# A change to a kernel

A Trainium2 kernel in raw Bass. Each change is traced through the code before it is run; then its result is given, and at the end why.

## The inputs

From the reference program:

~~~python
D_MODEL = 1024
BATCH = 1
SEQ = 256
DEPTH = 2
N_MIXERS = 2
N_GLA_LAYERS = (DEPTH + 1) // 2
N_ATTN_LAYERS = DEPTH // 2
GRID_W = 64
GLA_HEADS = 4
GLA_KEY_DIM = D_MODEL // 2
GLA_VAL_DIM = D_MODEL
GLA_DK = GLA_KEY_DIM // GLA_HEADS
GLA_DV = GLA_VAL_DIM // GLA_HEADS
GLA_GATE_RANK = 16
GLA_GATE_NORMALIZER = 16.0
GLA_CHUNK = 64
GLA_IN_DIM = 2 * GLA_KEY_DIM + 2 * GLA_VAL_DIM + 2 * GLA_GATE_RANK
ATTN_HEAD_DIM = 128
ATTN_Q_HEADS = D_MODEL // ATTN_HEAD_DIM
ATTN_KV_HEADS = 2
ATTN_GROUP = ATTN_Q_HEADS // ATTN_KV_HEADS
ATTN_QKV_DIM = (ATTN_Q_HEADS + 2 * ATTN_KV_HEADS) * ATTN_HEAD_DIM
QUERY_BLOCK = 128
ROPE_THETA = 10000.0
ROPE_PAIRS_PER_AXIS = ATTN_HEAD_DIM // 4
D_FF = 2816
CONV_WIDTH = 3
NORM_EPS = 1e-6
DEPTH_2 = 1
D_CONV = 1024
CONV_WIDTH_2 = 31
RWKV_HEAD = 64
RWKV_HEADS = D_MODEL // RWKV_HEAD
D_RWKV = RWKV_HEADS * RWKV_HEAD
DECAY_LORA = 64
AAA_LORA = 64
TS_WIDTH = 3 * D_RWKV + DECAY_LORA + AAA_LORA
RMS_EPS = 1e-6
LN_EPS = 1e-5
def setup_inputs(seed=0):
    out = dict(first_inputs(seed))
    for name, value in second_inputs(seed + 1).items():
        if name != "x":
            out[name + "_2"] = value
    return out
def setup_inputs(seed=0):
    import zlib
    import numpy as np
    out = dict(_drawn_inputs(seed))
    spreads = {}
    factors = {'norm_mix': 4.296,
     'norm_ffn': 5.729,
     'gla_b_gate_f': 2.891,
     'gla_b_gate_b': 2.954,
     'gla_norm': 8.0,
     'attn_q_norm': 23.378,
     'attn_k_norm': 28.658,
     'ffn_b_conv': 5.969,
     'ada_b_2': 8.0,
     'norm_g_2': 3.24,
     'conv_b_2': 64.0,
     'conv_ln_g_2': 64.0,
     'conv_ln_b_2': 64.0,
     'rwkv_w2_2': 64.0,
     'rwkv_a0_2': 8.0,
     'rwkv_a2_2': 3.282,
     'rwkv_k_k_2': 64.0,
     'rwkv_k_a_2': 8.0,
     'rwkv_gn_g_2': 52.12,
     'rwkv_gn_b_2': 64.0}
    for name, (base, spread) in spreads.items():
        noise = np.random.default_rng([zlib.crc32(name.encode()), seed]).standard_normal(out[name].shape)
        drawn = base * np.exp(spread * noise) if base else spread * noise
        out[name] = __import__('jax').numpy.asarray(drawn.astype(out[name].dtype))
    for name, factor in factors.items():
        out[name] = (out[name] * factor).astype(out[name].dtype)
    return out
~~~

## The kernel

This version passes the check below. Parts that the changes do not touch are left out, as marked.

~~~python
from contextlib import ExitStack
import numpy as np
import concourse.bass as bass
from concourse import mybir
F32 = mybir.dt.float32
F32R = mybir.dt.float32r
I32 = mybir.dt.int32
ALU = mybir.AluOpType
ACT = mybir.ActivationFunctionType
AX_X = mybir.AxisListType.X
P = 128
D = 1024
T = 256
KT = D // P
# ... lines 15 to 20 left out
RING = 3
BW = 256
# ... lines 23 to 27 left out
N_GIN = 0
# ... lines 29 to 31 left out
N_AOUT = N_QKV + 6
# ... lines 33 to 52 left out
NAME_AT = {_n: _item for _item, _n in PLACE.items()}
# ... lines 54 to 72 left out
NV = _at
# ... lines 74 to 81 left out
NCST = _at
def constants():
# ... lines 84 to 100 left out
    for lev in range(6):
        a, b = np.arange(P)[:, None], np.arange(64)[None, :]
        h, a = 1 << lev, a % 64
        lo, hi = (a, b) if lev == 0 else (b, a)
# ... lines 105 to 111 left out
class Chain:
    def __init__(self, eng, sem):
        self.eng, self.sem, self.n, self.turn = eng, sem, 0, None
    def done(self, ins):
        ins.then_inc(self.sem, 1)
        self.n += 1
# ... lines 118 to 120 left out
    def all(self, back=0):
        self.eng.wait_ge(self.sem, self.value(back))
    def step(self, ins):
        self.done(ins)
        self.all()
# ... lines 126 to 131 left out
def program(nc, a, out):
    with ExitStack() as ctx:
# ... lines 134 to 136 left out
        def sem(name):
            if name not in sems:
                sems[name] = ctx.enter_context(nc.semaphore(name))
            return sems[name]
        X = sb("x", [P, KT, T])
        HF = sb("hf", [P, KT, T])
        xh_at = nc.sbuf_base + -nc.sbuf_base % 32
        XP = sb("x_parts", [P, 2, KT, T], F32R)
        XH, XL = XP[:, 0, :, :], XP[:, 1, :, :]
# ... lines 146 to 149 left out
        GH, GL = GP[:, 0, :, :], GP[:, 1, :, :]
        RAW = sb("raw", [P, RING, KT, BW])
        WP = sb("w_parts", [P, 2, RING, KT, BW], F32R)
        WH, WL = WP[:, 0, :, :, :], WP[:, 1, :, :, :]
# ... lines 154 to 156 left out
        CYL, CYH = (CYP[:, part, 0:KT * T].rearrange("p (k t) -> p k t", k=KT) for part in range(2))
        CYP = CYP[:, :, 0:KT * T].rearrange("p a (k t) -> p a k t", k=KT)
        YH = nc.alloc_sbuf_tensor_at("rwkv_y_hi", [P, KT, T], F32R, offset=big_at + 8 * T * 4)[:]
# ... lines 160 to 167 left out
        WLH = nc.alloc_sbuf_tensor_at("w_lora_hi", [P, KT, P], F32R, offset=big_at + 57 * T * 4)[:]
        WLL = nc.alloc_sbuf_tensor_at("w_lora_lo", [P, KT, P], F32R, offset=big_at + 24 * T * 4)[:]
        V = sb("vecs", [P, NV])
        C = sb("consts", [P, NCST])
        U = sb("u", [P, 2, 2, T + 2])
        RS = sb("rs", [P, T])
        small = sb("small", [P, 64])
        mod = sb("mod", [P, 32])
        LNR = sb("ln_rstd_tile", [P, T])
# ... lines 177 to 179 left out
        eps_rms, eps_ln, eps_gn, half_ln = (C[:, NCST - 4 + j:NCST - 3 + j] for j in range(4))
        UPS = [ctx.enter_context(nc.psum_tensor(f"banks{2 * i}{2 * i + 1}", [P, 2, 512], F32))[:] for i in range(2)]
        PS = [UPS[i // 2][:, i % 2, :] for i in range(4)]
# ... lines 183 to 187 left out
        def vec(name, j=0, n=1):
            return V[:, COL[name] + j:COL[name] + j + n]
        ident, ones, blk = cst("ident"), cst("ones"), cst("blk")
        def big(j, n=KT):
            return BIG[:, j, 0:n, :]
        BT = BIG[:, :, :, :].rearrange("p j k t -> p (j k) t")
# ... lines 194 to 197 left out
        raw_landed = [sem(f"raw_landed{i}") for i in range(RING)]
        w_hi_ready, w_lo_ready, block_done = sem("w_hi_ready"), sem("w_lo_ready"), sem("block_done")
# ... lines 200 to 205 stand in the diff
            act.wait_ge(raw_landed[n % RING], 16 * (n // RING + 1) + 16 * i)
            if n >= RING:
                act.wait_ge(block_done, n - RING + 1 + RING * i)
            nc.scalar.activation(WH[:, n % RING, :, :], RAW[:, n % RING, :, :], ACT.Copy)\
                .then_inc(w_hi_ready, 1)
        def split_lo(eng, n, i=0):
            eng.wait_ge(w_hi_ready, n + 1 + RING * i)
            eng.tensor_tensor(WL[:, n % RING, :, :], RAW[:, n % RING, :, :],
                              WH[:, n % RING, :, :].bitcast(F32), ALU.subtract).then_inc(w_lo_ready, 1)
        def load(sp, n, src, i=0):
            if n >= RING:
                sp.wait_ge(w_lo_ready, n - RING + 1 + RING * i)
# ... lines 218 to 220 left out
            sp.dma_start(dst, src).then_inc(raw_landed[n % RING], 16)
        def split_hi_half(act, n, half):
            if half == 0:
                act.wait_ge(raw_landed[n % RING], 16 * (n // RING + 1))
                act.wait_ge(block_done, n - RING + 1)
            ks = slice(4 * half, 4 * half + 4)
            ins = nc.scalar.activation(WH[:, n % RING, ks, :], RAW[:, n % RING, ks, :], ACT.Copy)
            if half:
                ins.then_inc(w_hi_ready, 1)
        def split_lo_half(dve, n, half):
            if half == 0:
                dve.wait_ge(w_hi_ready, n + 1)
            ks = slice(4 * half, 4 * half + 4)
            ins = nc.vector.tensor_tensor(WL[:, n % RING, ks, :], RAW[:, n % RING, ks, :],
                                          WH[:, n % RING, ks, :].bitcast(F32), ALU.subtract)
            if half:
                ins.then_inc(w_lo_ready, 1)
        def cols(w, c0):
            return w[:, c0:c0 + BW].rearrange("(k p) n -> p k n", p=P)
# ... lines 240 to 247 left out
        def product(pe, n, bank, xh, xl, i=0, moving_weights=False, ready=None, between_halves=None):
# ... lines 249 to 264 left out
            last.then_inc(block_done, 1)
        def halved(pe, n, bank, i=0, ready=None):
            pe.wait_ge(w_lo_ready, n + 1 + RING * i)
# ... lines 268 to 277 left out
            last.then_inc(block_done, 1)
# ... lines 279 to 285 left out
        w_r = sb("w_r", [P, KT, 32])
        w_up = BT[:, 48:52, :].rearrange("p (d a) t -> p d (a t)", d=2)
        w_lora = BT[:, 24:28, :].rearrange("p a (b c) -> p (a b) c", c=128)
# ... lines 289 to 291 left out
        @block.sync
# ... lines 293 to 307 stand in the diff
                .then_inc(sem("late_consts_landed"), 16)
            columns(a["gla_w_in"], N_GIN + 9, 9 * BW, 3)
            columns(a["gla_w_out"], N_GOUT, 0, 4)
# ... lines 311 to 327 left out
            sp.wait_ge(sem("attn_split"), QH)
            sp.dma_start(w_lora, w_in[:, 6 * D:6 * D + P].rearrange("(k p) n -> p k n", p=P))\
                .then_inc(sem("lora_landed"), 16)
            sp.dma_start(w2a2[0:64, :], a["rwkv_w2_2"]).then_inc(sem("lora_landed"), 16)
            sp.dma_start(w2a2[64:128, :], a["rwkv_a2_2"]).then_inc(sem("lora_landed"), 16)
# ... lines 333 to 336 left out
            for n in range(N_L3, N_END):
# ... lines 338 to 340 left out
                if (name, j) == ("val", 0):
                    sp.wait_ge(sem("normed"), 20)
# ... lines 343 to 361 left out
        ATT = sb("att", [P, 2, P])
# ... lines 363 to 401 left out
        LORA, Z = RS, ATT[:, :, :].rearrange("p a t -> p (a t)")
# ... lines 403 to 407 left out
        S8 = tiles(55, 8)
        CONV = HF
        GT = sb("gate_tiles", [P, 2, 2, T])
        TAPS = 31 * KT
        CSUM = U[:, 0, :, 0:T]
# ... lines 413 to 419 left out
                .then_inc(sem("rank_landed"), 16)
# ... lines 421 to 424 left out
                    pool.dma_start(w_up[rows, d, :], a[name]).then_inc(sem("rank_landed"), 16)
# ... lines 426 to 440 left out
        def put_blocks(s, names, last=24):
# ... lines 442 to 461 left out
        for k, q in enumerate((0, 1, 3, 5, 6, 7, 9)):
# ... lines 463 to 466 left out
            put_at(q // 24 - 1, q % 24, ("taps", TAPS * k // TAP_SLOTS, TAPS * (k + 1) // TAP_SLOTS))
# ... lines 468 to 479 stand in the diff
                s = n % RING
                for m in range(2):
                    for k in range(KT):
                        if m == 0 and k % 2 == 0:
                            pe.wait_ge(sem("early_split"), 4 * i + k // 2 + 1)
                        last = three(PS[bank][:, m * T:(m + 1) * T], WH[:, s, k, m * P:(m + 1) * P],
                                     WL[:, s, k, m * P:(m + 1) * P], eh[:, k, :], el[:, k, :], k == 0, k == KT - 1)
                        if m == 0 and k % 2:
                            pe.wait_ge(sem("squares_ready"), 4 * i + k // 2 + 1)
# ... lines 489 to 491 left out
                            if k == KT - 1:
                                summed.then_inc(sem("square_sums"), 1)
                last.then_inc(block_done, 1)
# ... lines 495 to 499 left out
            def mlp(layer, n0, e0):
                g0 = layer * (FI + 1)
                def ready(k):
# ... lines 503 to 509 left out
                def down(n, s, i=0, first=False, last=False):
                    pe.wait_ge(w_lo_ready, n + 1 + RING * i)
                    wh = WH[:, n % RING, :, :].rearrange("p (k c) n -> p k (c n)", k=2)
                    wl = WL[:, n % RING, :, :].rearrange("p (k c) n -> p k (c n)", k=2)
                    for k, m in [(k, m) for ms in ((range(4), range(4, 8)) if last else (range(8),))
# ... lines 515 to 522 left out
                            nc.tensor.matmul(ps, wh[:, k, ms], GH[:, gk, :], start=start, stop=False,
                                             skip_group_check=True)
                            nc.tensor.matmul(ps, wh[:, k, ms], GL[:, gk, :], start=False, stop=False,
                                             skip_group_check=True)
                            ins = nc.tensor.matmul(ps, wl[:, k, ms], GH[:, gk, :], start=False, stop=stop,
                                                   skip_group_check=True)
                            if stop and m in (1, 3, 5):
                                ins.then_inc(sem("down_summed"), 1)
                    ins.then_inc(block_done, 1)
# ... lines 532 to 541 left out
            def start_product(n):
                eh, el = EARLY[0]
                pe.wait_ge(w_lo_ready, n + 1)
                for m in range(2):
                    ms = slice(m * P, (m + 1) * P)
                    for k in range(KT):
# ... lines 548 to 561 stand in the diff
                                         skip_group_check=True)
# ... lines 563 to 582 stand in the diff
                    last = nc.tensor.matmul(PS[4 + 2 * d + h // 2][:, (h % 2) * T:(h % 2 + 1) * T],
                                            w_up[:, d, h * P:(h + 1) * P], RANK, start=True, stop=True)
                last.then_inc(sem("gate_logits"), 1)
            start_product(N_GIN + 1)
            for j in range(2, 8):
                if j >= RING:
                    pe.wait_ge(evacuated, E_GIN + j - RING + 1)
                product(pe, N_GIN + j, bank_of(N_GIN + j), XH, XL, moving_weights=j >= 4,
                        ready=normed_tile if j == 2 else None)
# ... lines 592 to 642 left out
            def gla_gate(j, m):
                n = N_GIN + 8 + j
                if m == 0:
                    pe.wait_ge(w_lo_ready, n + 1)
# ... lines 647 to 651 left out
                if m:
                    last.then_inc(block_done, 1)
# ... lines 654 to 661 left out
            def gla_out_part(j, first, last):
                n = N_GOUT + j
                if first == 0:
                    pe.wait_ge(w_lo_ready, n + 1)
                for k in range(first, last):
                    if k % 2 == 0:
                        pe.wait_ge(sem("gla_out_split"), k // 2 + 1)
                    for m in range(2):
                        ms = slice(m * P, (m + 1) * P)
                        ps, wh, wl = PS[bank_of(n)][:, m * T:(m + 1) * T], WH[:, n % RING, k, ms], WL[:, n % RING, k, ms]
                        nc.tensor.matmul(ps, wh, GH[:, k, :], start=k == 0 and m == 0, stop=False, skip_group_check=True)
                        nc.tensor.matmul(ps, wh, GL[:, k, :], start=False, stop=False, skip_group_check=True)
                        done = nc.tensor.matmul(ps, wl, GH[:, k, :], start=False, stop=k == KT - 1,
# ... lines 675 to 681 stand in the diff
            for h in range(GH_):
                gla_gate(h, 0)
# ... lines 684 to 742 left out
            def out_part(j, pair):
                n = N_AOUT + j
                if pair == 0 and j < RING:
# ... lines 746 to 752 stand in the diff
                pe.wait_ge(sem("attn_split"), 2 * pair + 2)
                for k in (2 * pair, 2 * pair + 1):
                    for m in range(2):
                        ps = PS[bank_of(n)][:, m * T:(m + 1) * T]
                        wh, wl = (w[:, n % RING, k, m * P:(m + 1) * P] for w in (WH, WL))
                        nc.tensor.matmul(ps, wh, GH[:, k, :], start=k == 0 and m == 0, stop=False,
                                         skip_group_check=True)
                        nc.tensor.matmul(ps, wh, GL[:, k, :], start=False, stop=False, skip_group_check=True)
                        last = nc.tensor.matmul(ps, wl, GH[:, k, :], start=False, stop=k == KT - 1,
                                                skip_group_check=True)
                if pair == 3:
                    last.then_inc(block_done, 1)
            def half_of(j, m):
                n = N_QKV + j
                if m == 0:
                    pe.wait_ge(w_lo_ready, n + 1)
# ... lines 769 to 782 left out
                if m:
                    last.then_inc(block_done, 1)
# ... lines 785 to 849 left out
                            pe.wait_ge(sem("early_split"), 16 + k // 2 + 1)
# ... lines 851 to 853 left out
                            pe.wait_ge(sem("squares_ready"), 16 + k // 2 + 1)
# ... lines 855 to 858 left out
                                sums_done.then_inc(sem("square_sums"), 1)
# ... lines 860 to 881 left out
            def operands(n, m, k):
                s, ms = n % RING, slice(m * P, (m + 1) * P)
                hi, lo = {"cout": (CYH, CYL), "rout": (YH, XL), "out": (GH, GL)}.get(NAME_AT[n][0], (XH, XL))
                return (PS[bank_of(n)][:, m * T:(m + 1) * T], WH[:, s, k, ms], WL[:, s, k, ms], hi[:, k, :],
                        lo[:, k, :])
            def unit(n, u):
                if u == 0:
                    pe.wait_ge(w_lo_ready, n + 1)
# ... lines 890 to 895 left out
                if u == 7:
                    last.then_inc(block_done, 1)
            def rout_part(j, k):
                n = N_ROUT + j
                if k == 0:
                    pe.wait_ge(w_lo_ready, n + 1)
                    bank_freed(n)
                pe.wait_ge(sem("rwkv_split"), k + 1)
                for m in range(2):
                    ps, wh, wl, xh, xl = operands(n, m, k)
                    nc.tensor.matmul(ps, wh, xh, start=k == 0 and m == 0, stop=False, skip_group_check=True)
                    nc.tensor.matmul(ps, wh, xl, start=False, stop=False, skip_group_check=True)
                    last = nc.tensor.matmul(ps, wl, xh, start=False, stop=k == KT - 1, skip_group_check=True)
                if k == KT - 1:
                    last.then_inc(block_done, 1)
            def whole(n):
                for u in range(8):
# ... lines 913 to 925 stand in the diff
            def slot(s, r):
# ... lines 927 to 932 left out
                        ln(item[1])
# ... lines 934 to 940 stand in the diff
                    pe.wait_ge(sem("gn_rstd"), p - 3)
                if p >= 2:
                    pe.wait_ge(sem("y_ready"), 5 * (p - 1))
                nc.tensor.matmul(PS[2][:, 0:T], w2a2[0:64, p * P:(p + 1) * P], LORA[0:64, :],
                                 start=True, stop=True)
                nc.tensor.matmul(PS[6][:, 0:T], w2a2[64:128, p * P:(p + 1) * P], LORA[64:128, :],
# ... lines 947 to 956 left out
            def gn(p, r):
# ... lines 958 to 964 stand in the diff
                sc = SC[p % 2]
# ... lines 966 to 977 left out
                elif r == 1:
# ... lines 979 to 991 left out
                    for rows, other in ACROSS:
                        nc.tensor.matmul(PS[4][other, 0:T], ident[rows, rows], XT0[rows, :], start=True, stop=False,
                                         skip_group_check=True)
# ... lines 995 to 1031 left out
            def chain(p, r):
# ... lines 1033 to 1035 left out
                if hop == 0:
# ... lines 1037 to 1052 left out
                    if c:
                        for rows in HEADS:
                            nc.tensor.matmul(PS[7][rows, oc], ST[rows, :], kr[rows, 1, c, :], start=False, stop=False,
                                             skip_group_check=True)
# ... lines 1057 to 1064 left out
                else:
# ... lines 1066 to 1070 left out
                    if c < NC - 1:
                        for x in range(2):
                            for rows in HEADS:
                                last = nc.tensor.matmul(PS[3][rows, 128:192], TK[p % 2][rows, c, x, :],
                                                        uv[x][rows, c, :], start=x == 0, stop=x == 1,
                                                        skip_group_check=True)
# ... lines 1077 to 1129 left out
                    pe.wait_ge(sem("squares_ready"), 20 + k + 1)
                    last = nc.tensor.matmul(PS[3][:, 0:T], ones, HF[:, k, :], start=k == 0, stop=k == KT - 1)
                last.then_inc(sem("square_sums"), 1)
# ... lines 1133 to 1142 left out
        def _(act):
# ... lines 1144 to 1148 left out
            def rsqrt(dst, sums, scale, eps, name):
                ch.step(nc.scalar.activation(dst, sums, ACT.Ln, scale=scale, bias=eps))
                nc.scalar.activation(dst, dst, ACT.Exp, scale=-0.5).then_inc(sem(name), 1)
# ... lines 1152 to 1156 left out
                        .then_inc(sem("squares_ready"), 1)
# ... lines 1158 to 1169 left out
                        .then_inc(sem("squares_ready"), 1)
            def norm_split(i, last=False, then=None, modulate=False):
                logs_and_exps()
                act.wait_ge(sem("square_sums"), i + 1)
# ... lines 1174 to 1200 left out
            def mlp(layer, n0):
# ... lines 1202 to 1215 left out
                def turn(i, down_split):
# ... lines 1217 to 1220 left out
                    act.wait_ge(block_done, n0 + 2 + RING * i)
# ... lines 1222 to 1228 left out
                for m, (convolved, count) in enumerate((("gate_half", layer + 1), ("gate_convolved", g0 + FI))):
# ... lines 1230 to 1232 left out
                    nc.scalar.activation(GH[:, 2 + m, :], HID[:, m, :], ACT.Copy).then_inc(sem("hidden_hi"), 1)
                split_hi(act, n0 + 3 * FI + 1)
            logs_and_exps()
            for g in range(4):
                act.wait_ge(sem(f"x_landed{g}"), 16 if g else 32)
                nc.scalar.activation(HF[:, 2 * g:2 * g + 2, :], X[:, 2 * g:2 * g + 2, :], ACT.Square)\
                    .then_inc(sem("squares_ready"), 1)
                for k in (2 * g, 2 * g + 1):
# ... lines 1241 to 1251 stand in the diff
            def normed_hi(g):
                act.wait_ge(sem("normed"), g + 1)
# ... lines 1254 to 1265 stand in the diff
                ch.step(nc.scalar.activation(TMP8[:, ds, :], TMP8[:, ds, :], ACT.Exp, scale=-1.0))
                nc.scalar.activation(TMP8[:, ds, :], TMP8[:, ds, :], ACT.Ln, bias=1.0).then_inc(sem("softplus_ready"), 1)
            for d in range(2):
                act.wait_ge(sem("gate_logits"), d + 1)
                name = "gla_b_gate_b" if d else "gla_b_gate_f"
# ... lines 1271 to 1277 stand in the diff
                n = N_GIN + 2 + j
                act.wait_ge(evacuated, E_GIN + 2 + j)
                act.wait_ge(block_done, n + 1)
                nc.scalar.activation(K[:, 2 * j:2 * j + 2, :], PS[bank_of(n)][:, :].rearrange("p (m t) -> p m t", m=2),
                                     ACT.Copy).then_inc(evacuated, 1)
            def decays(d):
                ds = slice(4 * d, 4 * d + 4)
                act.wait_ge(sem("gla_sums_ready"), d + 1)
                nc.scalar.activation(QD[:, ds, :], HF[:, ds, :], ACT.Exp, scale=1.0 / 16).then_inc(sem("gla_exps"), 1)
                nc.scalar.activation(KI[:, ds, :], HF[:, ds, :], ACT.Exp, scale=-1.0 / 16).then_inc(sem("gla_exps"), 1)
# ... lines 1288 to 1297 left out
            for j in range(4):
                n = N_GIN + 4 + j
                act.wait_ge(block_done, n + 1)
# ... lines 1301 to 1305 left out
            def turn_taken(h):
# ... lines 1307 to 1311 left out
                nc.scalar.activation(KET[h % 2], PS[4][:, :], ACT.Copy).then_inc(sem("ket_taken"), 1)
# ... lines 1313 to 1434 left out
            act.wait_ge(raw_landed[(N_AOUT + 3) % RING], 16 * ((N_AOUT + 3) // RING + 1))
            act.wait_ge(block_done, N_AOUT + 3 - RING + 1)
            for half, ready in enumerate((half_hi_ready, w_hi_ready)):
                s, ks = (N_AOUT + 3) % RING, slice(4 * half, 4 * half + 4)
                nc.scalar.activation(WH[:, s, ks, :], RAW[:, s, ks, :], ACT.Copy).then_inc(ready, 1)
# ... lines 1440 to 1452 left out
            early(4, lambda k: mod[:, 24 + k:25 + k])
# ... lines 1454 to 1468 stand in the diff
            loaded = [""]
# ... lines 1470 to 1473 left out
            def take_block(n):
# ... lines 1475 to 1478 left out
                act.wait_ge(block_done, n + 1)
# ... lines 1480 to 1496 left out
                elif name == "val":
                    act.wait_ge(sem("zeroed"), 3)
                    nc.scalar.activation(U31[:, js, 30:], ps, ACT.Copy).then_inc(evacuated, 1)
# ... lines 1500 to 1508 left out
                elif name == "gc":
                    act.wait_ge(sem("bonus_kept"), 2 * j + 2)
                    act.wait_ge(sem("v_turned"), 2 * j + 2)
                    table(name)
# ... lines 1513 to 1530 stand in the diff
                        split_hi_half(act, item[1], item[2])
# ... lines 1532 to 1540 left out
            def rwkv_y_hi(p):
                act.wait_ge(sem("rwkv_y"), p + 1)
                nc.scalar.activation(YH[:, p, :], R_[:, p, :], ACT.Copy).then_inc(sem("rwkv_y_hi"), 1)
# ... lines 1544 to 1660 left out
                nc.scalar.activation(HF[:, k, :], XB[:, k, :], ACT.Square).then_inc(sem("squares_ready"), 1)
# ... lines 1662 to 1665 left out
            act.wait_ge(sem("square_sums"), 6)
            rsqrt(RS, PS[3][:, 0:T], 1.0 / D, eps_rms, "rstd_ready")
        @block.vector
        def _(dve):
            ch = Chain(dve, sem("dve_steps"))
            v = nc.vector
            def spread(ap, shape):
                return ap.broadcast_to(shape)
# ... lines 1674 to 1695 left out
            def early_low(i, g, w):
# ... lines 1697 to 1704 left out
                ins.then_inc(sem("early_split"), 1)
            def times_rstd(dst, bank):
                v.tensor_tensor(dst, PS[bank][:, :].rearrange("p (m t) -> p m t", m=2),
                                spread(RS.unsqueeze(1), [P, 2, T]), ALU.mult).then_inc(evacuated, 1)
            def lo(n):
                if n < N_END:
                    split_lo(dve, n)
            def lo_by_halves(n):
                for half, ready in enumerate((half_lo_ready, w_lo_ready)):
                    s, ks = n % RING, slice(4 * half, 4 * half + 4)
# ... lines 1715 to 1721 stand in the diff
                for j in range(4):
                    if j == 2:
                        early_low(early[0], 0, early[1])
                    if n0 + j + 2 == N_AOUT + 3:
                        lo_by_halves(n0 + j + 2)
                    elif lo_from <= j < 3:
                        lo(n0 + j + 2)
                    dve.wait_ge(block_done, n0 + j + 1)
                    ps = PS[bank_of(n0 + j)][:, :].rearrange("p (m t) -> p m t", m=2)
                    d = dst[:, 2 * j:2 * j + 2, :]
                    v.tensor_tensor(d, d, ps, ALU.add).then_inc(out_added, 1)
# ... lines 1733 to 1738 left out
            def first_val(n0):
                dve.wait_ge(block_done, n0 + 1)
                times_rstd(U[:, 0, :, 1:T + 1], 2)
            def mlp(layer, n0, e0, early=None):
# ... lines 1743 to 1839 left out
                for q in range(4):
                    if q < 3:
                        dve.wait_ge(sem("down_summed"), 3 * layer + q + 1)
                    else:
                        dve.wait_ge(block_done, n0 + 3 * FI)
# ... lines 1845 to 1854 left out
            for at, value in ((eps_rms, EPS), (eps_ln, LN_EPS), (eps_gn, GN_EPS), (half_ln, 0.5 * float(np.log(65536.0)))):
                ch.done(v.memset(at, value))
            ch.done(v.memset(ATT[:, :, :], 0.0))
            ch.done(v.memset(U[:, :, :, 0:1], 0.0))
            ch.step(v.memset(U[:, :, :, T + 1:T + 2], 0.0))
# ... lines 1860 to 1874 stand in the diff
                    ins = v.scalar_tensor_tensor(HF[:, k, :], X[:, k, :], vec("norm_mix", k), RS[:, :], ALU.mult, ALU.mult)
                ins.then_inc(sem("normed"), 1)
            def normed_low(g):
                gs = slice(2 * g, 2 * g + 2)
# ... lines 1879 to 1881 left out
            def queries(j):
                n = N_GIN + j
                dve.wait_ge(block_done, n + 1)
                v.scalar_tensor_tensor(Q[:, 2 * j:2 * j + 2, :], PS[bank_of(n)][:, :].rearrange("p (m t) -> p m t", m=2),
                                       float(P) ** -0.5, spread(RS.unsqueeze(1), [P, 2, T]), ALU.mult, ALU.mult)\
                    .then_inc(evacuated, 1)
            normed_pair(0)
# ... lines 1889 to 1904 stand in the diff
            def log_sums(d):
                ds = slice(4 * d, 4 * d + 4)
                dve.wait_ge(sem("softplus_ready"), d + 1)
                ch.step(v.scalar_tensor_tensor(LA[:, ds, :], LA[:, ds, :], 0.0, TMP8[:, ds, :], ALU.min, ALU.subtract))
# ... lines 1909 to 2120 left out
            def scaled(j):
                banks = ((2, 1), (4, 5))[j]
                dve.wait_ge(block_done, N_L3 + j + 1)
                for m in range(2):
                    v.tensor_copy(SHIFTED[:, 2 * j + m:2 * j + m + 1], PS[banks[m]][:, T:T + 1])
                    v.tensor_scalar(U[:, j, m, 0:1], PS[banks[m]][:, T:T + 1], -1.0, None, ALU.mult)
                    ins = v.tensor_tensor(U[:, j, m, 1:T + 1], PS[banks[m]][:, 0:T], RS, ALU.mult)
# ... lines 2128 to 2134 stand in the diff
                dve.wait_ge(evacuated, taken(N_L3 + j))
                for m in range(2):
                    ins = v.scalar_tensor_tensor(RKV[:, 8 * j + m, :], U[:, j, m, 0:T], vec("rwkv_mu_2", 8 * j + m),
                                                 RKV[:, 8 * j + m, :], ALU.mult, ALU.add)
# ... lines 2139 to 2145 stand in the diff
                .then_inc(sem("lora_steps"), 1)
            use_shifted(1)
            dve.wait_ge(sem("shifted"), 2)
            ch.done(v.memset(U[:, :, :, 0:1], 0.0))
# ... lines 2150 to 2155 left out
            def use_block(n):
# ... lines 2157 to 2168 left out
                    v.tensor_tensor(U31[:, js, 30:], U31[:, js, 30:], GT[:, j % 2, :, :], ALU.mult)\
                        .then_inc(sem("gate_applied"), 1)
# ... lines 2171 to 2177 stand in the diff
                    dve.sem_inc(sem("conv_y"), 1)
                elif name == "cout":
                    dve.wait_ge(block_done, n + 1)
                    v.tensor_tensor(GC[:, js, :], GC[:, js, :], PS[bank_of(n)][:, :].rearrange("p (m t) -> p m t", m=2),
                                    ALU.mult).then_inc(sem("cout_used"), 1)
            def rwkv_y_lo(first, last):
                dve.wait_ge(sem("rwkv_y_hi"), last)
                v.tensor_tensor(XL[:, first:last, :], R_[:, first:last, :], YH[:, first:last, :].bitcast(F32),
                                ALU.subtract).then_inc(sem("rwkv_split"), last - first)
            tap_at = []
            def taps(first, last):
                for u in range(first, last):
# ... lines 2190 to 2196 left out
                    else:
                        dve.wait_ge(sem("dve_steps"), tap_at[u - 2])
                        ins = v.scalar_tensor_tensor(CONV[:, k, :], U31[:, k, j:j + T], vec("conv_k_2", KT * j + k),
                                                     CONV[:, k, :], ALU.mult, ALU.add)
                    ch.done(ins)
# ... lines 2202 to 2208 stand in the diff
                ch.done(v.tensor_tensor(CSUM, CSUM, CONV[:, 4:6, :], ALU.add))
            def ln(step):
                if step == 1:
                    dve.wait_ge(sem("ln_sums"), 1)
# ... lines 2213 to 2230 stand in the diff
                        split_lo_half(dve, item[1], item[2])
                    elif item[0] == "use":
                        use_block(item[1])
                    elif item[0] == "conv_y_lo":
                        js = slice(2 * item[1], 2 * item[1] + 2)
# ... lines 2236 to 2419 left out
~~~

## The check

Each version is built for the chip and then run in the instruction-level simulator with its race detector on. The run must end, and the outputs must be finite and agree with the reference within bounds. A version can fail by a data race, a semaphore race, a deadlock, NaN or inf, wrong values, a read of memory that it has not written, or a refusal by the build. The simulator fills memory that was never written with NaN and refuses most reads of bytes that still belong to an earlier tile.

## Change 1, to the kernel above

~~~diff
--- before.py
+++ after.py
@@ -200,6 +200,7 @@
         evacuated = sem("evacuated")
         out_added = sem("out_added")
         consts_landed = sem("consts_landed")
+        quarter_landed = [sem(f"quarter_landed{g}") for g in range(3)] + [raw_landed[N_GIN]]
         half_hi_ready, half_lo_ready = sem("half_hi_ready"), sem("half_lo_ready")
         first_ones = LNR[:, 0:P]
         def split_hi(act, n, i=0):
@@ -293,15 +294,15 @@
         def _(sp):
             sp.dma_start(V[:, 0:KT], a["vecs"][:, 0:KT]).then_inc(sem("x_landed0"), 16)
             for g in range(4):
-                sp.dma_start(X[:, 2 * g:2 * g + 2, :], a["x"][:, 2 * g:2 * g + 2, :]).then_inc(sem(f"x_landed{g}"), 16)
-            for half, landed in enumerate((sem("first_half_landed"), raw_landed[N_GIN])):
-                ks = slice(4 * half, 4 * half + 4)
-                sp.dma_start(RAW[:, N_GIN, ks, :], cols(a["gla_w_in"], 0)[:, ks, :]).then_inc(landed, 16)
-            sp.dma_start(V[:, KT:], a["vecs"][:, KT:]).then_inc(consts_landed, 16)
+                ks = slice(2 * g, 2 * g + 2)
+                sp.dma_start(X[:, ks, :], a["x"][:, ks, :]).then_inc(sem(f"x_landed{g}"), 16)
+                sp.dma_start(RAW[:, N_GIN, ks, :], cols(a["gla_w_in"], 0)[:, ks, :]).then_inc(quarter_landed[g], 16)
             def columns(w, n0, c0, count):
                 for j in range(count):
                     load(sp, n0 + j, cols(w, c0 + j * BW))
-            columns(a["gla_w_in"], N_GIN + 1, BW, 2)
+            columns(a["gla_w_in"], N_GIN + 1, BW, 1)
+            sp.dma_start(V[:, KT:], a["vecs"][:, KT:]).then_inc(sem("vecs_landed"), 16)
+            columns(a["gla_w_in"], N_GIN + 2, 2 * BW, 1)
             sp.dma_start(C[:, 0:MIXER_CONSTS], a["consts"][:, 0:MIXER_CONSTS]).then_inc(consts_landed, 16)
             columns(a["gla_w_in"], N_GIN + 3, 3 * BW, 6)
             sp.dma_start(C[:, MIXER_CONSTS:NCST - 4], a["consts"][:, MIXER_CONSTS:NCST - 4])\
@@ -468,12 +469,13 @@
         put(4, 10, ("three_pairs",))
         @block.tensor
         def _(pe):
-            def sums(i, ones=ones):
-                for g in range(4):
-                    pe.wait_ge(sem("squares_ready"), 4 * i + g + 1)
-                    for k in (2 * g, 2 * g + 1):
-                        last = nc.tensor.matmul(PS[3][:, 0:T], ones, HF[:, k, :], start=k == 0, stop=k == KT - 1)
-                last.then_inc(sem("square_sums"), 1)
+            def first_sums(g):
+                pe.wait_ge(sem("squares_ready"), g + 1)
+                for k in (2 * g, 2 * g + 1):
+                    last = nc.tensor.matmul(PS[3][:, 0:T], first_ones, HF[:, k, :], start=k == 0, stop=k == KT - 1,
+                                            skip_group_check=True)
+                if g == 3:
+                    last.then_inc(sem("square_sums"), 1)
             def early_product(i, n, bank):
                 eh, el = EARLY[i]
                 pe.wait_ge(w_lo_ready, n + 1)
@@ -548,14 +550,15 @@
                         last = three(PS[bank_of(n)][:, m * T:(m + 1) * T], WH[:, n % RING, k, ms],
                                      WL[:, n % RING, k, ms], eh[:, k, :], el[:, k, :], k == 0, k == KT - 1)
                 last.then_inc(block_done, 1)
-            def first_product():
+            def first_quarter(g):
                 eh, el = EARLY[0]
                 s, bank = N_GIN % RING, bank_of(N_GIN)
-                for k in range(KT):
-                    if k == 0:
-                        pe.wait_ge(half_lo_ready, 1)
-                    elif k == KT // 2:
-                        pe.wait_ge(w_lo_ready, N_GIN + 1)
+                pe.wait_ge(sem("early_split"), g + 1)
+                if g < 3:
+                    pe.wait_ge(half_lo_ready, g + 1)
+                else:
+                    pe.wait_ge(w_lo_ready, N_GIN + 1)
+                for k in (2 * g, 2 * g + 1):
                     for m in range(2):
                         ms, ps = slice(m * P, (m + 1) * P), PS[bank][:, m * T:(m + 1) * T]
                         nc.tensor.matmul(ps, WH[:, s, k, ms], eh[:, k, :], start=k == 0 and m == 0, stop=False,
@@ -563,20 +566,23 @@
                         nc.tensor.matmul(ps, WH[:, s, k, ms], el[:, k, :], start=False, stop=False, skip_group_check=True)
                         last = nc.tensor.matmul(ps, WL[:, s, k, ms], eh[:, k, :], start=False, stop=k == KT - 1,
                                                 skip_group_check=True)
-                last.then_inc(block_done, 1)
+                if g == 3:
+                    last.then_inc(block_done, 1)
             def normed_tile(k):
                 if k % 2 == 0:
                     pe.wait_ge(sem("rms_split"), k // 2 + 1)
             pe.wait_ge(sem("zeroed"), 2)
-            sums(0, first_ones)
+            for g in range(3):
+                first_sums(g)
+                first_quarter(g)
+            first_sums(3)
             pe.wait_ge(sem("rank_on_dve"), 1)
             for k in range(KT):
                 rows = slice(32 * (k % 4), 32 * (k % 4) + 32)
                 last = nc.tensor.matmul(PS[7][rows, 0:T], w_r[:, k, :], X[:, k, :], start=k < 4, stop=k >= 4,
                                         skip_group_check=True)
             last.then_inc(sem("rank_rows"), 1)
-            pe.wait_ge(sem("early_split"), 4)
-            first_product()
+            first_quarter(3)
             pe.wait_ge(sem("rank_on_dve"), 2)
             for d in range(2):
                 for h in range(GH_):
@@ -675,7 +681,7 @@
                                                 skip_group_check=True)
                 if last == KT:
                     done.then_inc(block_done, 1)
-            pe.wait_ge(consts_landed, 32)
+            pe.wait_ge(consts_landed, 16)
             pe.wait_ge(sem("gla_decayed"), 1)
             pe.wait_ge(evacuated, E_GIN + 8)
             gla_scores(0)
@@ -746,7 +752,7 @@
                     pe.wait_ge(w_lo_ready, n + 1)
                     pe.wait_ge(evacuated, E_QKV + 4 + j)
                 elif pair == 0:
-                    pe.wait_ge(half_lo_ready, 2)
+                    pe.wait_ge(half_lo_ready, 4)
                     pe.wait_ge(out_added, 5)
                 elif pair == 2 and j == RING:
                     pe.wait_ge(w_lo_ready, n + 1)
@@ -913,13 +919,13 @@
                     unit(n, u)
             def ln(step):
                 if step == 0:
-                    pe.wait_ge(sem("conv_done"), 1)
+                    pe.wait_ge(sem("ln_on_dve"), 1)
                     pe.wait_ge(sem("gn_rstd"), 5)
                     for m in range(2):
                         last = nc.tensor.matmul(PS[2][:, 0:T], ones, CSUM[:, m, :], start=m == 0, stop=m == 1)
                     last.then_inc(sem("ln_sums"), 1)
                 if step == 3:
-                    pe.wait_ge(sem("ln_steps"), 2)
+                    pe.wait_ge(sem("ln_on_dve"), 3)
                     for m in range(2):
                         last = nc.tensor.matmul(PS[2][:, 0:T], ones, S8[:, m, :], start=m == 0, stop=m == 1)
                     last.then_inc(sem("ln_sums"), 1)
@@ -934,7 +940,7 @@
             def cols64(c):
                 return slice(c * CH, (c + 1) * CH)
             def pre_activations(p):
-                pe.wait_ge(sem("lora_ready"), 1)
+                pe.wait_ge(sem("lora_on_act"), 3)
                 if p:
                     pe.wait_ge(sem("bonus_kept"), p)
                 if p >= 4:
@@ -958,7 +964,7 @@
                 if r == 9:
                     pe.wait_ge(sem("bonus_kept"), min(8, p + 4))
                     if p >= 5:
-                        pe.wait_ge(sem("ln_rstd"), 1)
+                        pe.wait_ge(sem("ln_on_act"), 2)
                     pe.wait_ge(sem("gn_squares"), p + 1)
                     nc.tensor.matmul(PS[2][:, 0:T], blk, GNS, start=True, stop=True).then_inc(sem("gn_sums"), 1)
             def middle(p, r):
@@ -1241,11 +1247,10 @@
                     ins = nc.scalar.activation(EARLY[0][0][:, k, :], X[:, k, :], ACT.Identity,
                                                scale=vec("norm_mix", k))
                 ins.then_inc(sem("early_hi"), 1)
-            for half, (landed, ready) in enumerate(((sem("first_half_landed"), half_hi_ready),
-                                                    (raw_landed[N_GIN], w_hi_ready))):
-                ks = slice(4 * half, 4 * half + 4)
-                act.wait_ge(landed, 16)
-                nc.scalar.activation(WH[:, N_GIN, ks, :], RAW[:, N_GIN, ks, :], ACT.Copy).then_inc(ready, 1)
+                act.wait_ge(quarter_landed[g], 16)
+                ks = slice(2 * g, 2 * g + 2)
+                nc.scalar.activation(WH[:, N_GIN, ks, :], RAW[:, N_GIN, ks, :], ACT.Copy)\
+                    .then_inc(half_hi_ready if g < 3 else w_hi_ready, 1)
             act.wait_ge(sem("zeroed"), 2)
             act.wait_ge(sem("square_sums"), 1)
             rsqrt(RS, PS[3][:, 0:T], 1.0 / D, eps_rms, "rstd_ready")
@@ -1254,12 +1259,10 @@
                 nc.scalar.activation(XH[:, 2 * g:2 * g + 2, :], HF[:, 2 * g:2 * g + 2, :], ACT.Copy)\
                     .then_inc(sem("rms_hi"), 1)
             normed_hi(0)
+            split_hi(act, N_GIN + 1)
             normed_hi(1)
-            split_hi(act, N_GIN + 1)
             normed_hi(2)
-            normed_hi(3)
-            split_hi(act, N_GIN + 2)
-            act.wait_ge(consts_landed, 32)
+            act.wait_ge(sem("vecs_landed"), 16)
             def log_terms(d):
                 ds = slice(4 * d, 4 * d + 4)
                 ch.step(nc.scalar.activation(TMP8[:, ds, :], LA[:, ds, :], ACT.Abs))
@@ -1271,7 +1274,11 @@
                 for h in range(GH_):
                     last = nc.scalar.activation(LA[:, 4 * d + h, :], PS[4 + 2 * d + h // 2][:, (h % 2) * T:(h % 2 + 1) * T],
                                                 ACT.Identity, bias=vec(name, h))
-                ch.step(last)
+                ch.done(last)
+                if d == 0:
+                    split_hi(act, N_GIN + 2)
+                    normed_hi(3)
+                ch.all()
                 log_terms(d)
                 split_hi(act, N_GIN + 3 + d)
             def keys_taken(j):
@@ -1454,15 +1461,15 @@
             split_hi(act, N_L3 + 2)
             norm_split(4, modulate=True)
             act.wait_ge(sem("lora_landed"), 48)
-            nc.scalar.activation(WLH, w_lora, ACT.Copy).then_inc(sem("lora_hi"), 1)
+            nc.scalar.activation(WLH, w_lora, ACT.Copy).then_inc(sem("lora_on_act"), 1)
             take_shifted(0)
             split_hi(act, N_L3 + 3)
             take_shifted(1)
             act.wait_ge(sem("lora_rows"), 1)
-            nc.scalar.activation(Z, PS[3][:, 0:T], ACT.Copy).then_inc(sem("lora_taken"), 1)
+            nc.scalar.activation(Z, PS[3][:, 0:T], ACT.Copy).then_inc(sem("lora_on_act"), 1)
             split_hi(act, N_L3 + 4)
             act.wait_ge(sem("lora_steps"), 2)
-            nc.scalar.activation(LORA[0:64, :], LORA[0:64, :], ACT.Tanh).then_inc(sem("lora_ready"), 1)
+            nc.scalar.activation(LORA[0:64, :], LORA[0:64, :], ACT.Tanh).then_inc(sem("lora_on_act"), 1)
             def split_hi_whole(n):
                 split_hi_half(act, n, 0)
                 split_hi_half(act, n, 1)
@@ -1513,18 +1520,18 @@
                     nc.scalar.activation(GC[:, js, :], ps, ACT.Sigmoid).then_inc(evacuated, 1)
             def ln(step):
                 if step == 2:
-                    act.wait_ge(sem("ln_steps"), 1)
-                    nc.scalar.activation(S8, CONV, ACT.Square).then_inc(sem("ln_squares"), 1)
+                    act.wait_ge(sem("ln_on_dve"), 2)
+                    nc.scalar.activation(S8, CONV, ACT.Square).then_inc(sem("ln_on_act"), 1)
                 if step == 4:
                     table("log_exp")
                     act.wait_ge(sem("ln_sums"), 2)
-                    rsqrt(LNR, PS[2][:, 0:T], 1.0 / D, eps_ln, "ln_rstd")
+                    rsqrt(LNR, PS[2][:, 0:T], 1.0 / D, eps_ln, "ln_on_act")
                 if step == 6:
-                    act.wait_ge(sem("conv_normed"), 1)
+                    act.wait_ge(sem("ln_on_dve"), 4)
                     table("silu")
                     for g in range(KT):
                         ins = nc.scalar.activation(CONV[:, g, :], CONV[:, g, :], ACT.Silu, bias=vec("conv_ln_b_2", g))
-                    ins.then_inc(sem("conv_silu"), 1)
+                    ins.then_inc(sem("ln_on_act"), 1)
             def slot(s, r):
                 for item in between.get((s, r), ()):
                     if item[0] == "hi":
@@ -1715,7 +1722,7 @@
                     if half:
                         dve.wait_ge(w_hi_ready, n + 1)
                     else:
-                        dve.wait_ge(half_hi_ready, 2 if n else 1)
+                        dve.wait_ge(half_hi_ready, 4)
                     v.tensor_tensor(WL[:, s, ks, :], RAW[:, s, ks, :], WH[:, s, ks, :].bitcast(F32), ALU.subtract)\
                         .then_inc(ready, 1)
             def add_projection(n0, a0, dst, early, lo_from=0):
@@ -1860,15 +1867,21 @@
             dve.sem_inc(sem("zeroed"), 1)
             eh, el = EARLY[0]
             for g in range(4):
+                ks = slice(2 * g, 2 * g + 2)
                 dve.wait_ge(sem("early_hi"), g + 1)
                 for k in (2 * g, 2 * g + 1):
                     ins = v.scalar_tensor_tensor(el[:, k, :], X[:, k, :], vec("norm_mix", k), eh[:, k, :].bitcast(F32),
                                                  ALU.mult, ALU.subtract)
                 ins.then_inc(sem("early_split"), 1)
-            dve.wait_ge(sem("rank_landed"), 9 * 16)
-            v.tensor_tensor(w_r[:, :, :], w_r[:, :, :], spread(vec("norm_mix", 0, KT).unsqueeze(2), [P, KT, 32]),
-                            ALU.mult).then_inc(sem("rank_on_dve"), 1)
-            lo_by_halves(N_GIN)
+                if g == 3:
+                    dve.wait_ge(sem("rank_landed"), 9 * 16)
+                    v.tensor_tensor(w_r[:, :, :], w_r[:, :, :], spread(vec("norm_mix", 0, KT).unsqueeze(2), [P, KT, 32]),
+                                    ALU.mult).then_inc(sem("rank_on_dve"), 1)
+                    dve.wait_ge(w_hi_ready, N_GIN + 1)
+                else:
+                    dve.wait_ge(half_hi_ready, g + 1)
+                v.tensor_tensor(WL[:, N_GIN, ks, :], RAW[:, N_GIN, ks, :], WH[:, N_GIN, ks, :].bitcast(F32),
+                                ALU.subtract).then_inc(half_lo_ready if g < 3 else w_lo_ready, 1)
             dve.wait_ge(sem("rstd_ready"), 1)
             def normed_pair(g):
                 for k in (2 * g, 2 * g + 1):
@@ -1889,16 +1902,16 @@
             dve.wait_ge(sem("rank_rows"), 1)
             v.tensor_tensor(RANK, PS[7][:, 0:T], RS[:, :], ALU.mult).then_inc(sem("rank_on_dve"), 1)
             normed_pair(1)
+            normed_pair(2)
+            lo(N_GIN + 1)
             normed_low(0)
-            normed_pair(2)
+            normed_pair(3)
             normed_low(1)
-            normed_pair(3)
-            lo(N_GIN + 1)
+            lo(N_GIN + 2)
             queries(0)
             normed_low(2)
             normed_low(3)
-            lo(N_GIN + 2)
-            dve.wait_ge(consts_landed, 32)
+            dve.wait_ge(consts_landed, 16)
             def chunks(ap):
                 return ap.rearrange("p k (c t) -> p (k c) t", t=CH)
             shape = [P, 16, CH]
@@ -2128,7 +2141,7 @@
                 ins.then_inc(sem("first_scaled"), 1)
             norm(4, last_mix, modulate=True)
             scaled(0)
-            dve.wait_ge(sem("lora_hi"), 1)
+            dve.wait_ge(sem("lora_on_act"), 1)
             v.tensor_tensor(WLL, w_lora, WLH.bitcast(F32), ALU.subtract).then_inc(sem("lora_steps"), 1)
             scaled(1)
             def use_shifted(j):
@@ -2139,7 +2152,7 @@
                 ins.then_inc(sem("shifted"), 1)
             use_shifted(0)
             lo(N_L3 + 3)
-            dve.wait_ge(sem("lora_taken"), 1)
+            dve.wait_ge(sem("lora_on_act"), 2)
             v.tensor_tensor(LORA[:, 1:T], Z[:, 0:T - 1], Z[:, 1:T], ALU.subtract)
             ch.step(v.tensor_scalar(LORA[:, 0:1], Z[:, 0:1], -1.0, None, ALU.mult))
             v.scalar_tensor_tensor(LORA, LORA, vec("rwkv_mu_2", 24), Z, ALU.mult, ALU.add)\
@@ -2171,7 +2184,7 @@
                 elif name == "og":
                     dve.wait_ge(evacuated, taken(n))
                     if j == 0:
-                        dve.wait_ge(sem("conv_silu"), 1)
+                        dve.wait_ge(sem("ln_on_act"), 3)
                     v.tensor_tensor(CONV[:, js, :], CONV[:, js, :], GT[:, j % 2, :, :], ALU.mult)\
                         .then_inc(sem("gate_applied"), 1)
                     dve.wait_ge(sem("gate_applied"), 4 + j + 1)
@@ -2202,7 +2215,7 @@
                     tap_at.append(ch.n)
                 if last == TAPS:
                     ch.all()
-                    v.tensor_tensor(CSUM, CSUM, CONV[:, 6:8, :], ALU.add).then_inc(sem("conv_done"), 1)
+                    v.tensor_tensor(CSUM, CSUM, CONV[:, 6:8, :], ALU.add).then_inc(sem("ln_on_dve"), 1)
             def three_pairs_added():
                 dve.wait_ge(sem("dve_steps"), tap_at[3 * 62 - 1])
                 ch.step(v.tensor_tensor(CSUM, CONV[:, 0:2, :], CONV[:, 2:4, :], ALU.add))
@@ -2213,18 +2226,18 @@
                     for g in range(KT):
                         ins = v.scalar_tensor_tensor(CONV[:, g, :], PS[2][:, 0:T], -1.0 / D, CONV[:, g, :],
                                                      ALU.mult, ALU.add)
-                    ins.then_inc(sem("ln_steps"), 1)
+                    ins.then_inc(sem("ln_on_dve"), 1)
                 if step == 3:
-                    dve.wait_ge(sem("ln_squares"), 1)
+                    dve.wait_ge(sem("ln_on_act"), 1)
                     ch.step(v.tensor_tensor(S8[:, 0:4, :], S8[:, 0:4, :], S8[:, 4:8, :], ALU.add))
                     v.tensor_tensor(S8[:, 0:2, :], S8[:, 0:2, :], S8[:, 2:4, :], ALU.add)\
-                        .then_inc(sem("ln_steps"), 1)
+                        .then_inc(sem("ln_on_dve"), 1)
                 if step == 5:
-                    dve.wait_ge(sem("ln_rstd"), 1)
+                    dve.wait_ge(sem("ln_on_act"), 2)
                     for g in range(KT):
                         ins = v.scalar_tensor_tensor(CONV[:, g, :], CONV[:, g, :], vec("conv_ln_g_2", g), LNR,
                                                      ALU.mult, ALU.mult)
-                    ins.then_inc(sem("conv_normed"), 1)
+                    ins.then_inc(sem("ln_on_dve"), 1)
             def slot(s, r):
                 for item in between.get((s, r), ()):
                     if item[0] == "lo":
~~~

### Trace

1. Hunks in order.
- Semaphores: `quarter_landed` = three new ones plus `raw_landed[N_GIN]`.
- SP: X and RAW slot 0 loads interleaved by quarters. `V[:, KT:]` moves to `vecs_landed`, between the loads of blocks 1 and 2.
- PE: `sums`/`first_product` become `first_sums(g)`/`first_quarter(g)`, on PS[3] and bank_of(0).
- PE: the `consts_landed` wait goes 32 to 16; the `half_lo_ready` wait goes 2 to 4.
- PE: ln, `pre_activations` and gn wait on `ln_on_dve`, `lora_on_act`, `ln_on_act`.
- ACT: quarter splits of WH slot 0; blocks 1, 2 and `normed_hi` reordered; `ch.step` opened into `ch.done`/`ch.all`; lora and ln names merged.
- DVE: quarter splits of WL slot 0, `half_hi_ready` wait 4, reordered norm and lo calls, `consts_landed` 16, merged names.

2. Quarter loads. For g=0 the pieces are X[:, 0:2], RAW[:, 0, 0:2]; for g=3, 6:8. Together they cover all 8 k tiles. Quarters 0..2 each raise their own semaphore to 16, so two DMAs in flight cannot satisfy one another's wait. Quarter 3 raises `raw_landed[0]` to 16, and block 3 raises it to 32, which `split_hi(3)` asks for as 16*(3//3+1). `x_landed0` still totals 32 from V[:, 0:KT] and X quarter 0. Counts agree.

3. ACT, DVE and PE in the opening loop.
- g=0: ACT squares (`squares_ready` 1), writes eh (`early_hi` 1), waits `quarter_landed[0]` 16, writes WH (`half_hi_ready` 1). DVE writes el (`early_split` 1), waits `half_hi_ready` 1, writes WL (`half_lo_ready` 1). PE waits `squares_ready` 1, `early_split` 1, `half_lo_ready` 1.
- g=2: the same with 3 everywhere.
- g=3: ACT raises `w_hi_ready` to 1; DVE waits `rank_landed` 144, raises `rank_on_dve` 1, waits `w_hi_ready` 1, raises `w_lo_ready` 1. PE runs `first_sums(3)`, waits `rank_on_dve` 1, issues rank matmuls, then `first_quarter(3)`.

No edge goes from PE back to ACT or DVE inside this loop. ACT then waits `square_sums` 1, given before the rank matmuls. No cycle.

4. Could interleaving two open accumulation groups destroy partial sums? The sums group is in bank 3 with start at k=0; the product group starts only at k=0, m=0 in bank_of(0). The Trainium skill's PSUM page says a start clears bits only in its own bank and quadrants. bank_of is left out; however, ACT's `rsqrt` reads PS[3] after `square_sums` while PE was already free to run `first_product` in the earlier version, which would collide if the banks were equal. For the product, m=1 at k=0 finds bits clear and overwrites columns T..2T, and later k adds. `block_done` rises once, at g=3. The stop flag falls at k=7, and both groups carry `skip_group_check=True`.

5. Is RAW slot 0 overwritten by block 3 too soon? `load` for n=3 waits `w_lo_ready` 1, raised by the fourth WL subtract. The three earlier subtracts precede it on the strictly FIFO DVE queue, and each waited on ACT's corresponding copy. WH slot 0 is rewritten by `split_hi(3)` after `block_done` 1, following all quarters' in-order matmuls. Closed.

6. Totals of half semaphores. `half_hi_ready`: 3 at the start, 1 at N_AOUT+3, total 4; `lo_by_halves` waits 4. `half_lo_ready`: 3 plus 1, total 4; `out_part` waits 4. The value 3 cannot satisfy either. Each has one incrementing engine.

7. Reordered ACT against DVE.
- ACT: normed_hi(0), split_hi(1), normed_hi(1), normed_hi(2), `vecs_landed`, `gate_logits` 1, LA writes, split_hi(2), normed_hi(3), log_terms(0), split_hi(3).
- DVE: pair 0, rank, pairs 1 and 2, lo(1), low(0), pair 3, low(1), lo(2), queries(0), low(2), low(3).

lo(1) needs `w_hi_ready` 2, after only `normed` 1 and the block 1 load. `gate_logits` 1 needs `rank_on_dve` 2 and `first_quarter(3)`, both independent of lo(1). lo(2) needs `w_hi_ready` 3, which follows `gate_logits` 1. queries(0) needs `block_done` 1. low(3) needs normed_hi(3), which needs pair 3, placed before lo(2). normed_low's wait line is left out; its natural counterpart `rms_hi` rises in order 1..4. `start_product(1)` needs `w_lo_ready` 2 from lo(1). No cycle is found.

8. Does opening `ch.step(last)` lose the LA dependency? `ch.done` attaches the increment to the fourth activation, split_hi(2) and normed_hi(3) use no chain count, and `ch.all()` still stands before log_terms reads LA. For d=1 the pair is adjacent.

9. Do V readers miss the separated load? ACT reads the gate biases after `vecs_landed` 16. Before that only norm_mix is used, inside V[:, 0:KT]. DVE now waits only for C, but `log_sums` waits `softplus_ready`, raised by ACT after its V wait, so later DVE reads are ordered through ACT. PE needs C constants, covered by `consts_landed` 16 with exactly one DMA on it. SP issues C before block 3's wait on `w_lo_ready`, so it cannot be held up.

10. Merged LN semaphores. `ln_on_dve`: CSUM 1, centred CONV 2, S8 sums 3, normed 4; waits are PE 1, ACT 2, PE 3, ACT 4. `ln_on_act`: squares 1, rstd 2, silu 3; waits are DVE 1, DVE 2, PE gn 2, DVE og 3. `rsqrt` puts just one increment on the named semaphore, its Ln going to `ch`. Steps run in dependency order on each engine, so no stage can meet a later stage's count early.

11. `lora_on_act`: WLH 1, Z 2, Tanh 3; waits are DVE 1, DVE 2, PE 3. Tanh follows `lora_steps` 2, so LORA[64:128] from DVE is ordered for PE as well. Removed names have no remaining printed user; any left-out waiter cannot be judged.

12. Legality and weighing. No operand changes engine or memory type, quarter slices are ordinary, and the semaphore count falls: ten old names leave, seven arrive. The riskiest new access is PE reading quarter g of WL while ACT and DVE prepare the next; `half_lo_ready` g+1, raised by that very subtract, closes it. The forecast is a clean run, the remaining doubt resting on left-out waits.

Verdict before the run: it passes the check (chance of passing: 88 in 100).

### Result

The version passed the check. It also gave the right result on a Trainium2 chip.

## Why change 1 passed

A near version deadlocked:

~~~text
DeadlockException: Deadlock detected!
simulate(): machine quiescent with 63 timeline(s) still parked — deadlock:
  core 0 I-11584: parked on SemWait { wait: SyncWait { sync_type: semaphore, id: 211, ant_name: Some("ln_on_act"), wait_mode: sem_ge_imm, wait_value: Some(2), wait_reg: None }, receive_overhead_ns: 7 }
  core 0 I-11781: parked on SemWait { wait: SyncWait { sync_type: semaphore, id: 96, ant_name: Some("barrier_Pool_Activation_PE_DVE_SP_gather"), wait_mode: sem_ge_imm, wait_value: Some(4), wait_reg: None }, receive_overhead_ns: 8 }
[cut]
~~~

From that version to this one:

~~~diff
--- before.py
+++ after.py
@@ -1526,5 +1526,5 @@
                     table("log_exp")
                     act.wait_ge(sem("ln_sums"), 2)
-                    rsqrt(LNR, PS[2][:, 0:T], 1.0 / D, eps_ln, "ln_rstd")
+                    rsqrt(LNR, PS[2][:, 0:T], 1.0 / D, eps_ln, "ln_on_act")
                 if step == 6:
                     act.wait_ge(sem("ln_on_dve"), 4)
~~~

The most fragile point is the merged LN count. `ln_on_act` must rise three times, all on ACT: the squares in step 2, the reciprocal deviation in step 4, the last Silu in step 6. DVE waits for 1, 2 and 3, and PE's `gn` waits for 2 when p >= 5.

The second increment comes only from `rsqrt(LNR, PS[2][:, 0:T], 1.0 / D, eps_ln, "ln_on_act")`, because `rsqrt` ends in `.then_inc(sem(name), 1)`.

The near version passed `"ln_rstd"` there, a name that no printed line of this version waits on. Its `ln_on_act` stopped at 1. DVE step 5 waits for 2 before it raises `ln_on_dve` to 4, and ACT step 6 waits for that 4 before the Silu that could raise `ln_on_act` again. No other printed line raises it, so the wait stays unmet.

The message shows I-11584 parked on `ln_on_act` with `wait_value: Some(2)`. It names no engine, so this is DVE step 5 or PE `gn`. I-11781 on the barrier at 4 is likely an engine that had finished and waited for the rest.

The deciding rule comes from the code: a counted wait needs every increment it counts, on the same semaphore. The message confirms the missing second one.

The trace in hindsight. The forecast was right. Step 10 decided it: it counted squares 1, rstd 2, silu 3 against the waits and noted that `rsqrt` puts one increment on the named semaphore, the very increment the near version lacked.

Step 3 is false where it says g=2 is "the same with 3 everywhere": `act.wait_ge(quarter_landed[g], 16)` waits for 16 on that quarter's own semaphore. Its other counts are 3.

Step 7 guessed `normed_low`'s wait, step 8 relied on the unprinted `value`, and step 11 left open whether an unseen line still waits on a removed name. The pass settles these for the simulator: nothing hung and no race was reported. The chip run gave the right result.

To carry over. When several one-shot semaphores are merged into one counted semaphore, list every increment in order, including those that a helper makes through a name argument, and match the running count to each wait.
